# The FFN down projection moved onto the seven-product paired GEMM, accumulating straight into the residual tiles

A Trainium2 kernel in Tile, reviewed for correctness before it was run.

## The reference

~~~python
import math
import jax, jax.numpy as jnp
from jax import lax
import numpy as np
D_MODEL = 2048
BATCH = 1
SEQ = 256
DEPTH = 1
MEM_LEN = 256
ATT_HEADS = 8
HEAD_DIM = 128
ATT_WIDTH = ATT_HEADS * HEAD_DIM
IDX_HEADS = 16
IDX_DIM = 64
TOPK_MAX = 256
Q_BLOCK = 128
POOL_WINDOWS = (2, 4, 8, 16)
N_POOL = len(POOL_WINDOWS)
POOL_GROUP = 128
POOL_WIDTH = N_POOL * POOL_GROUP
MEM_HEADS = 4
MEM_WIDTH = MEM_HEADS * HEAD_DIM
N_BRANCH = 3
D_FF = 5632
ALPHA = (2 * DEPTH) ** 0.25
BETA = (8 * DEPTH) ** -0.25
LN_EPS = 1e-5
SPLIT_SIZES = (ATT_WIDTH, ATT_WIDTH, ATT_WIDTH, IDX_HEADS * IDX_DIM, IDX_DIM, IDX_HEADS, POOL_WIDTH, MEM_WIDTH, N_BRANCH * D_MODEL)
SPLIT_IDX = tuple(int(v) for v in np.cumsum(SPLIT_SIZES)[:-1])
D_IN = int(sum(SPLIT_SIZES))
kernel_name = "hybrid_dsa_pool_mem_macaron_deepnorm"
f32 = jnp.float32
def layer_norm(x, g, b):
    x32 = x.astype(f32)
    mu = jnp.mean(x32, axis=-1, keepdims=True)
    var = jnp.mean(jnp.square(x32 - mu), axis=-1, keepdims=True)
    y = (x32 - mu) * lax.rsqrt(var + LN_EPS) * g.astype(f32) + b.astype(f32)
    return y.astype(x.dtype)
def swiglu(x, w_up, w_down):
    a, u = jnp.split(x @ w_up, 2, axis=-1)
    return (jax.nn.silu(a) * u) @ w_down
def alibi_slopes(n):
    return jnp.exp2(-8.0 * jnp.arange(1, n + 1, dtype=f32) / n)
def dsa_attention(q, k, v, q_idx, k_idx, w_idx):
    B, S = q.shape[0], q.shape[1]
    topk = min(TOPK_MAX, S // 4)
    nb = S // Q_BLOCK
    slopes = alibi_slopes(ATT_HEADS)
    key_pos = jnp.arange(S, dtype=jnp.int32)
    scale = HEAD_DIM ** -0.5
    def blockify(a):
        return a.reshape((B, nb, Q_BLOCK) + a.shape[2:]).swapaxes(0, 1)
    def one_block(args):
        qb, qib, wb, start = args
        q_pos = start + jnp.arange(Q_BLOCK, dtype=jnp.int32)
        causal = key_pos[None, :] <= q_pos[:, None]
        logits = jnp.einsum('bqhd,bsd->bqhs', qib, k_idx, preferred_element_type=f32) * (IDX_DIM ** -0.5)
        wts = wb.astype(f32) * (IDX_HEADS ** -0.5)
        score = jnp.einsum('bqh,bqhs->bqs', wts, jax.nn.relu(logits))
        score = jnp.where(causal[None], score, -jnp.inf)
        _, sel = lax.top_k(score, topk)
        valid = sel <= q_pos[None, :, None]
        k_sel = jax.vmap(lambda a, i: a[i])(k, sel)
        v_sel = jax.vmap(lambda a, i: a[i])(v, sel)
        s = jnp.einsum('bqhd,bqkhd->bqhk', qb, k_sel, preferred_element_type=f32) * scale
        dist = (q_pos[None, :, None] - sel).astype(f32)
        s = s - slopes[None, None, :, None] * dist[:, :, None, :]
        s = jnp.where(valid[:, :, None, :], s, -jnp.inf)
        p = jax.nn.softmax(s, axis=-1).astype(v.dtype)
        return jnp.einsum('bqhk,bqkhd->bqhd', p, v_sel)
    starts = jnp.arange(nb, dtype=jnp.int32) * Q_BLOCK
    out = lax.map(one_block, (blockify(q), blockify(q_idx), blockify(w_idx), starts))
    return out.swapaxes(0, 1).reshape(B, S, ATT_HEADS * HEAD_DIM)
def multiscale_pool(u, w_pool, pool_scale):
    B, S, _ = u.shape
    ug = u.reshape(B, S, N_POOL, POOL_GROUP).astype(f32)
    c = jnp.pad(jnp.cumsum(ug, axis=1), ((0, 0), (1, 0), (0, 0), (0, 0)))
    t = jnp.arange(S)
    outs = []
    for g, w in enumerate(POOL_WINDOWS):
        lo = jnp.maximum(t - w + 1, 0)
        cnt = (t - lo + 1).astype(f32)
        mean = (c[:, t + 1, g] - c[:, lo, g]) / cnt[None, :, None]
        outs.append(mean - ug[:, :, g])
    pooled = jnp.stack(outs, axis=2).astype(u.dtype)
    mixed = jnp.einsum('bsgc,gcd->bsgd', pooled, w_pool)
    return mixed.reshape(B, S, POOL_WIDTH) * pool_scale
def memory_attention(qm, mem, w_mem_kv):
    B, S = qm.shape[0], qm.shape[1]
    kv = (mem @ w_mem_kv).reshape(B, mem.shape[1], 2, MEM_HEADS, HEAD_DIM)
    km, vm = kv[:, :, 0], kv[:, :, 1]
    s = jnp.einsum('bqhd,bmhd->bhqm', qm, km, preferred_element_type=f32) * (HEAD_DIM ** -0.5)
    p = jax.nn.softmax(s, axis=-1).astype(vm.dtype)
    return jnp.einsum('bhqm,bmhd->bqhd', p, vm).reshape(B, S, MEM_WIDTH)
def token_mix(h, mem, w_in, b_gate, w_mem_kv, w_pool, pool_scale, w_br_att, w_br_pool, w_br_mem, w_out):
    B, S, D = h.shape
    z = h @ w_in
    q, k, v, qi, ki, wi, u, qm, gl = jnp.split(z, SPLIT_IDX, axis=-1)
    hd = (B, S, ATT_HEADS, HEAD_DIM)
    a = dsa_attention(q.reshape(hd), k.reshape(hd), v.reshape(hd), qi.reshape(B, S, IDX_HEADS, IDX_DIM), ki, wi)
    p = multiscale_pool(u, w_pool, pool_scale)
    m = memory_attention(qm.reshape(B, S, MEM_HEADS, HEAD_DIM), mem, w_mem_kv)
    gates = jax.nn.sigmoid((gl + b_gate).astype(f32)).astype(h.dtype).reshape(B, S, N_BRANCH, D)
    y = gates[:, :, 0] * (a @ w_br_att) + gates[:, :, 1] * (p @ w_br_pool) + gates[:, :, 2] * (m @ w_br_mem)
    return y @ w_out
def setup_inputs(seed: int = 0) -> dict:
    key = jax.random.key(seed)
    ks = jax.random.split(key, 21)
    L, D = DEPTH, D_MODEL
    def n(k, shape, scale):
        return jax.random.normal(k, shape, jnp.float32) * scale
    return {
        "x": n(ks[0], (BATCH, SEQ, D), 1.0),
        "mem": n(ks[1], (BATCH, MEM_LEN, D), 1.0),
        "w_ffn1_up": n(ks[2], (L, D, 2 * D_FF), D ** -0.5),
        "w_ffn1_down": n(ks[3], (L, D_FF, D), BETA * D_FF ** -0.5),
        "ln1_g": 1.0 + n(ks[4], (L, D), 0.02),
        "ln1_b": n(ks[5], (L, D), 0.02),
        "w_in": n(ks[6], (L, D, D_IN), D ** -0.5),
        "b_gate": n(ks[7], (L, N_BRANCH * D), 0.1),
        "w_mem_kv": n(ks[8], (L, D, 2 * MEM_WIDTH), D ** -0.5),
        "w_pool": n(ks[9], (L, N_POOL, POOL_GROUP, POOL_GROUP), POOL_GROUP ** -0.5),
        "pool_scale": 1.0 + n(ks[10], (L, POOL_WIDTH), 0.02),
        "w_br_att": n(ks[11], (L, ATT_WIDTH, D), ATT_WIDTH ** -0.5),
        "w_br_pool": n(ks[12], (L, POOL_WIDTH, D), POOL_WIDTH ** -0.5),
        "w_br_mem": n(ks[13], (L, MEM_WIDTH, D), MEM_WIDTH ** -0.5),
        "w_out": n(ks[14], (L, D, D), BETA * D ** -0.5),
        "ln2_g": 1.0 + n(ks[15], (L, D), 0.02),
        "ln2_b": n(ks[16], (L, D), 0.02),
        "w_ffn2_up": n(ks[17], (L, D, 2 * D_FF), D ** -0.5),
        "w_ffn2_down": n(ks[18], (L, D_FF, D), BETA * D_FF ** -0.5),
        "ln3_g": 1.0 + n(ks[19], (L, D), 0.02),
        "ln3_b": n(ks[20], (L, D), 0.02),
    }
def reference(x, mem, w_ffn1_up, w_ffn1_down, ln1_g, ln1_b, w_in, b_gate, w_mem_kv, w_pool, pool_scale, w_br_att, w_br_pool, w_br_mem, w_out, ln2_g, ln2_b, w_ffn2_up, w_ffn2_down, ln3_g, ln3_b):
    h = x
    for l in range(DEPTH):
        h = layer_norm(ALPHA * h + 0.5 * swiglu(h, w_ffn1_up[l], w_ffn1_down[l]), ln1_g[l], ln1_b[l])
        mix = token_mix(h, mem, w_in[l], b_gate[l], w_mem_kv[l], w_pool[l], pool_scale[l], w_br_att[l], w_br_pool[l], w_br_mem[l], w_out[l])
        h = layer_norm(ALPHA * h + mix, ln2_g[l], ln2_b[l])
        h = layer_norm(ALPHA * h + 0.5 * swiglu(h, w_ffn2_up[l], w_ffn2_down[l]), ln3_g[l], ln3_b[l])
    return h
_drawn_inputs = setup_inputs
def setup_inputs(seed=0):
    import zlib
    import numpy as np
    out = dict(_drawn_inputs(seed))
    spreads = {}
    factors = {'b_gate': 5.65,
     'pool_scale': 166.624,
     'ln2_g': 2.717,
     'ln2_b': 2.872,
     'ln3_g': 24.785,
     'ln3_b': 24.433,
     'mem': 4.005,
     'ln1_b': 3.775,
     'w_mem_kv': 3.942,
     'w_br_mem': 3.864,
     'w_br_att': 6.968}
    for name, (base, spread) in spreads.items():
        noise = np.random.default_rng([zlib.crc32(name.encode()), seed]).standard_normal(out[name].shape)
        drawn = base * np.exp(spread * noise) if base else spread * noise
        out[name] = __import__('jax').numpy.asarray(drawn.astype(out[name].dtype))
    for name, factor in factors.items():
        out[name] = (out[name] * factor).astype(out[name].dtype)
    return out
~~~

## The kernel before

This version passed the check below.

~~~python
from contextlib import ExitStack, nullcontext
import numpy as np
import concourse.bass as bass
import concourse.tile as tile
from concourse import mybir
from concourse._compat import with_exitstack
F32 = mybir.dt.float32
F32R = mybir.dt.float32r
AF = mybir.ActivationFunctionType
ALU = mybir.AluOpType
AX = mybir.AxisListType
PSUM = bass.MemoryType.PSUM
DRAM = bass.MemoryType.DRAM
P = 128
SEQ = 256
D_MODEL = 2048
D_FF = 5632
KD = D_MODEL // P
KF = D_FF // P
NFF = D_FF // 512
ND = D_MODEL // 512
ATT_HEADS = 8
IDX_HEADS = 16
MEM_HEADS = 4
TOPK = 64
WINDOWS = (2, 4, 8, 16)
ALPHA = 2.0 ** 0.25
EPS = 1e-5
SCALE = P ** -0.5
BIG = 1e38
TAKEN = -3e38
W_CHUNKS = dict(q=(0, 1), k=(2, 3), v=(4, 5), qi=(6, 7), u=(8,), qm=(9,))
GL0 = 10
PAGES = dict(pg=22, gt=6)
TMPS = 8
HIDDEN = ((0, 4), (4, 8), (8, NFF))
class Layer:
    def __init__(self, ctx, tc):
        self.tc, self.nc = tc, tc.nc
        pool = lambda name, **kw: ctx.enter_context(tc.tile_pool(name=name, bufs=1, **kw))
        self.sb = pool("sb")
        self.ps = pool("ps", space=PSUM)
        self.dram = pool("dram", space=DRAM)
        self.n = 0
        self.waiting = []
    def after_mark(self):
        return self.tc.issue_after(self.mark.ins)
    def later(self, stages):
        self.waiting.append(stages)
    def tick(self):
        while self.waiting:
            if next(self.waiting[0], self) is not self:
                return True
            self.waiting.pop(0)
        return False
    def drain(self):
        while self.tick():
            pass
    def tile(self, tag, shape, dt=F32, bufs=1):
        self.n += 1
        return self.sb.tile(shape, dt, name=f"{tag}_{self.n}", tag=tag, bufs=bufs)
    def page(self, dt=F32, tag="pg"):
        return self.tile(tag, [P, 1024], dt, PAGES[tag])
    def pages(self, n, dt=F32R, tags=()):
        return [self.page(dt, tags[i] if i < len(tags) else "pg") for i in range(n)]
    def tmp(self, shape=(P, 512), dt=F32):
        return self.tile("tmp", list(shape), dt, TMPS)
    def acc(self):
        self.n += 1
        return self.ps.tile([P, 512], F32, name=f"acc_{self.n}", tag="ps", bufs=8)
    def tr(self):
        self.n += 1
        return self.ps.tile([P, 512], F32, name=f"tr_{self.n}", tag="ps", bufs=8)
    def split(self, h, l, src):
        self.nc.scalar.copy(h, src)
        self.nc.vector.tensor_sub(l, src, h.bitcast(F32))
    def split_scaled(self, h, l, src, scale):
        self.nc.scalar.activation(h, src, AF.Copy, scale=scale)
        self.nc.vector.scalar_tensor_tensor(l, src, scale, h.bitcast(F32), op0=ALU.mult, op1=ALU.subtract)
    def raw(self, shape=(P, 2, 512)):
        return self.tile("raw", list(shape), F32, 9)
    def load_half(self, src, i):
        raw = self.raw()
        self.nc.sync.dma_start(raw, src[:, 2 * i:2 * i + 2, :])
        return raw
    def halves(self, raw, paged=False):
        if paged:
            h, l = (self.page(F32R).rearrange("p (k n) -> p k n", k=2) for _ in range(2))
        else:
            h = self.tile("wh", [P, 2, 512], F32R, 4)
            l = self.tile("wl", [P, 2, 512], F32R, 4)
        self.split(h, l, raw)
        return h, l
    def load_w(self, src, paged=False, cut=None):
        out = []
        for i in range(2):
            if cut is not None:
                cut(i)
            out.append(self.halves(self.load_half(src, i), paged))
        return out
    def gemm(self, act, w, groups, head=0, tail=0, before=None, cut=None):
        nc = self.nc
        accs = [self.acc(), self.acc()]
        kts = 4 * groups
        def step(tt, kt, wh, wl):
            ah, al = act(kt, tt)
            for i, (a, b) in enumerate(((ah, wh), (ah, wl), (al, wh))):
                nc.tensor.matmul(accs[tt], lhsT=a, rhs=b, start=kt == 0 and i == 0, stop=kt == kts - 1 and i == 2)
        held = []
        for g in range(groups):
            if before is not None:
                before(g)
            ws = self.load_w(w[g], paged=g < head - 2 or groups - tail <= g < groups - 2,
                             cut=cut if g == 0 else None)
            parts = [(4 * g + kk, ws[kk // 2][0][:, kk % 2, :], ws[kk // 2][1][:, kk % 2, :]) for kk in range(4)]
            held += parts
            if g < head - 1 or groups > g + 1 > groups - tail:
                continue
            if g == head - 1 or g >= groups - tail:
                order = [(tt, part) for tt in range(2) for part in held]
            else:
                order = [(tt, part) for part in held for tt in range(2)]
            for tt, part in order:
                step(tt, *part)
            held = []
            self.tick()
        return accs
    def forms(self, hp, lp):
        nc = self.nc
        a = self.page()
        nc.vector.tensor_add(a, hp.bitcast(F32), lp.bitcast(F32))
        q = a.rearrange("p (j k i t) -> p i j k t", j=2, k=2, i=2)
        f = self.page()
        fv = f.rearrange("p (f k t) -> p f k t", f=4, k=2)
        nc.vector.tensor_sub(fv[:, 0], q[:, 1, 0], q[:, 1, 1])
        nc.vector.tensor_sub(fv[:, 1], fv[:, 0], q[:, 0, 0])
        nc.vector.tensor_sub(fv[:, 2], q[:, 0, 0], q[:, 1, 0])
        nc.vector.tensor_add(fv[:, 3], q[:, 0, 1], fv[:, 1])
        h, l = self.page(F32R), self.page(F32R)
        self.split(h, l, f)
        return h, l
    def pair(self, act, forms, w0, w1, groups, take):
        nc = self.nc
        banks, left = {}, {}
        others = range(1, groups)
        def add(bank, lhs, w, close=None):
            fresh = bank not in banks
            if fresh:
                banks[bank] = self.acc()
                left[bank] = {"00": 1, "01": 1, "10": 4, "11": 1}[bank] + 2 * len(others)
            left[bank] -= 1
            for k in range(2):
                ah, al = lhs(k)
                for i, (a, b) in enumerate(((ah, w[0]), (ah, w[1]), (al, w[0]))):
                    nc.tensor.matmul(banks[bank], lhsT=a, rhs=b[:, k, :], start=fresh and k == 0 and i == 0,
                                     stop=(close is not None or left[bank] == 0) and k == 1 and i == 2,
                                     skip_group_check=bank in ("10", "11"))
            if close is not None:
                take(close, banks[bank])
            if left[bank] == 0:
                take(bank, banks[bank])
        def quarter(g, i, j):
            return lambda k: act(4 * g + 2 * j + k, i)
        def form(i):
            return lambda k: tuple(v[:, (2 * i + k) * P:(2 * i + k + 1) * P] for v in forms)
        def whole(g, col, j):
            w = self.halves(self.load_half((w0, w1)[col][g], j))
            for i in range(2):
                add(f"{i}{col}", quarter(g, i, j), w)
        fill = [(g, 1, j) for j in range(2) for g in others]
        def filler():
            if fill:
                whole(*fill.pop(0))
        b00 = self.load_half(w0[0], 0)
        b01 = self.load_half(w1[0], 0)
        s = self.halves(b00)
        nc.vector.tensor_add(b00, b00, b01)
        add("10", quarter(0, 0, 0), s, "1")
        b10 = self.load_half(w0[0], 1)
        s = self.halves(b10)
        add("00", quarter(0, 0, 1), s)
        b11 = self.load_half(w1[0], 1)
        s = self.halves(b00)
        nc.vector.tensor_add(b00, b00, b11)
        add("11", form(0), s, "5")
        filler()
        self.tick()
        s = self.halves(b00)
        nc.vector.tensor_add(b00, b00, b10)
        add("10", form(1), s, "16")
        nc.vector.tensor_add(b01, b01, b11)
        filler()
        s = self.halves(b01)
        add("10", form(2), s, "167")
        filler()
        self.tick()
        s = self.halves(b11)
        add("01", form(3), s)
        filler()
        s = self.halves(b00)
        add("10", quarter(0, 1, 1), s)
        while fill:
            filler()
        self.tick()
        for g in others:
            for j in range(2):
                whole(g, 0, j)
    def act_pages(self, hp, lp):
        def act(kt, tt):
            s = slice((kt % 4) * 256 + tt * P, (kt % 4) * 256 + tt * P + P)
            return hp[kt // 4][:, s], lp[kt // 4][:, s]
        return act
    def transpose4(self, src):
        t = self.tr()
        for i in range(4):
            self.nc.tensor.transpose(t[:, i * P:(i + 1) * P], src[:, i * P:(i + 1) * P], self.ident)
        return t
    @staticmethod
    def part(page, tt):
        return page.rearrange("p (k t) -> p k t", k=4)[:, :, tt * P:(tt + 1) * P]
    def to_feature(self, src, hpage, lpage, tt, scale=None):
        t = self.transpose4(src).rearrange("p (k t) -> p k t", k=4)
        h, l = self.part(hpage, tt), self.part(lpage, tt)
        if scale is None:
            self.split(h, l, t)
        else:
            self.split_scaled(h, l, t, scale)
    def load_split_T(self, src, hp, lp, i, c=slice(0, 1024), paged=False):
        raw = self.page() if paged else self.raw((P, 1024))
        self.nc.scalar.dma_start(raw[:, c], src[:, 4 * i:4 * i + 4, :].rearrange("p k t -> p (k t)")[:, c])
        self.split(hp[i][:, c], lp[i][:, c], raw[:, c])
    def ffn(self, xh, xl, w_up, w_down, resid, g, b, finish, before_last=None, before=None, cut=None,
            filler=None):
        nc = self.nc
        act = self.act_pages(xh, xl)
        norm = Norm(self, resid, g, b)
        forms = None
        def place(ts, ph, pl):
            for tt in range(2):
                self.to_feature(ts[tt], ph, pl, tt)
                yield
        def up(j):
            s = {}
            def take(name, bank):
                if name in ("1", "5", "16", "167"):
                    s[name] = self.tmp()
                    nc.scalar.copy(s[name], bank)
                if name == "16":
                    nc.vector.tensor_sub(s["16"], s["5"], s["16"])
                elif name == "01":
                    nc.vector.tensor_add(s["16"], bank, s["16"])
                elif name == "11":
                    nc.vector.tensor_sub(s["167"], bank, s["167"])
                elif name == "00":
                    nc.vector.tensor_add(s["1"], bank, s["1"])
                elif name == "10":
                    s["10"] = bank
            self.pair(act, forms, w_up[j], w_up[NFF + j], 4, take)
            return (s["1"], s["10"]), (s["16"], s["167"])
        for lo, hi in HIDDEN:
            hh, hl = [], []
            for j in range(lo, hi):
                if j == 0:
                    a = self.gemm(act, w_up[0], 4, head=4 if before is None else 0, before=before, cut=cut)
                    u = self.gemm(act, w_up[NFF], 4)
                    forms = self.forms(xh[0], xl[0])
                else:
                    a, u = up(j)
                ph, pl = self.page(F32R), self.page(F32R)
                ts = [self.tmp(), self.tmp()]
                for tt, t in enumerate(ts):
                    nc.scalar.activation(t, a[tt], AF.Tanh, scale=0.5)
                    nc.vector.scalar_tensor_tensor(t, t, 1.0, a[tt], op0=ALU.add, op1=ALU.mult)
                    nc.vector.scalar_tensor_tensor(t, t, 0.25, u[tt], op0=ALU.mult, op1=ALU.mult)
                self.later(place(ts, ph, pl))
                hh.append(ph)
                hl.append(pl)
            last = hi == NFF
            if lo == 0:
                norm.load()
            if last:
                norm.load_scales()
            w = [w_down[n][lo:hi] for n in range(ND)]
            norm.add(self.act_pages(hh, hl), w, hi - lo, lo == 0, last, before_last,
                     3 if before_last is None else 2)
        norm.finish(finish, filler)
    def project_norm(self, act, w, groups, resid, g, b, finish):
        norm = Norm(self, resid, g, b)
        norm.load()
        norm.load_scales()
        norm.add(act, w, groups, True, True, None, 4)
        norm.finish(finish)
    def norm_to_feature(self, dram):
        def finish():
            hp = self.pages(ND)
            lp = self.pages(ND)
            self.out_pages = (hp, lp)
            def sink(tt, n, zz):
                self.to_feature(zz, hp[n], lp[n], tt)
                self.nc.gpsimd.dma_start(dram[tt * P:(tt + 1) * P, 512 * n:512 * n + 512], zz)
            return sink
        return finish
    def softmax(self, s, src, m):
        nc = self.nc
        st = self.tile("sm", [P, 4], F32, 4)
        nc.vector.tensor_reduce(st[:, 0:1], src, axis=AX.X, op=ALU.max, negate=True)
        nc.scalar.activation(s, src, AF.Exp, bias=st[:, 0:1], accum_out=st[:, 1:2])
        nc.vector.reciprocal(st[:, 2:3], st[:, 1:2])
        nc.vector.tensor_scalar(s, s, st[:, 2:3], None, op0=ALU.mult)
    def mm3(self, out, ah, al, bh, bl, start=True, stop=True):
        for i, (a, b) in enumerate(((ah, bh), (ah, bl), (al, bh))):
            self.nc.tensor.matmul(out, lhsT=a, rhs=b, start=start and i == 0, stop=stop and i == 2)
    def attend_heads(self, heads, qh, ql, kh, kl, vh, vl, oh, ol, base, causal, bias=None):
        nc = self.nc
        o = [None]
        def probabilities(i):
            out = []
            for tt in range(2):
                m = P if causal and tt == 0 else 2 * P
                qs = slice(i * 256 + tt * P, i * 256 + tt * P + P)
                ks = slice(i * 256, i * 256 + m)
                sc = self.tr()
                self.mm3(sc[:, :m], qh[:, qs], ql[:, qs], kh[:, ks], kl[:, ks])
                s = self.tile("s1", [P, 256], F32, 4)
                if bias is not None:
                    dist, msel = bias
                    nc.vector.scalar_tensor_tensor(s[:, :m], dist[:, tt, :m], 2.0 ** -(base + i + 1), sc[:, :m],
                                                   op0=ALU.mult, op1=ALU.add)
                    nc.vector.tensor_tensor(s[:, :m], s[:, :m], msel[:, tt, :m], op=ALU.min)
                    self.softmax(s[:, :m], s[:, :m], m)
                else:
                    self.softmax(s[:, :m], sc[:, :m], m)
                out.append((s, m))
            return out
        def turn(probs):
            pt = self.tr()
            for tt, (s, m) in enumerate(probs):
                for st in range(m // P):
                    c = (st * 2 + tt) * P
                    nc.tensor.transpose(pt[:, c:c + P], s[:, st * P:(st + 1) * P], self.ident)
            ph = self.tile("pt", [P, 2, 256], F32R, 2)
            pl = self.tile("pt", [P, 2, 256], F32R, 2)
            if causal:
                for st in range(2):
                    self.split(ph[:, st, st * P:], pl[:, st, st * P:], pt[:, st * 384:st * 256 + 256])
            else:
                self.split(ph.rearrange("p a t -> p (a t)"), pl.rearrange("p a t -> p (a t)"), pt)
            return ph, pl
        def weigh(i, ph, pl):
            if i % 2 == 0:
                o[0] = self.tr()
            oo = o[0][:, (i % 2) * 256:(i % 2) * 256 + 256]
            for st in range(2):
                t0 = P if causal and st else 0
                vs = slice(st * 512 + i * P, st * 512 + i * P + P)
                self.mm3(oo[:, t0:], vh[:, vs], vl[:, vs], ph[:, st, t0:], pl[:, st, t0:],
                         start=st == 0, stop=st == 1)
            if i % 2:
                c = slice((i - 1) * 256, (i + 1) * 256)
                self.split(oh[:, c], ol[:, c], o[0])
        probs, turned = {}, {}
        for i in range(heads + 2):
            if i >= 2:
                weigh(i - 2, *turned.pop(i - 2))
            if 1 <= i <= heads:
                turned[i - 1] = turn(probs.pop(i - 1))
            if i < heads:
                probs[i] = probabilities(i)
            yield
class Norm:
    def __init__(self, layer, resid, g, b):
        self.layer, self.nc = layer, layer.nc
        self.resid, self.g, self.b = resid, g, b
    def load(self):
        L = self.layer
        self.z = [L.page(tag="gt") for _ in range(ND)]
        for n in range(ND):
            for tt in range(2):
                L.mark = self.nc.gpsimd.dma_start(self.z[n][:, 512 * tt:512 * tt + 512],
                                                  self.resid[tt * P:(tt + 1) * P, 512 * n:512 * n + 512])
    def load_scales(self):
        L = self.layer
        self.gb = [L.page(tag="gt" if i < 2 else "pg") for i in range(ND)]
        with L.after_mark():
            for n in range(ND):
                for i, v in enumerate((self.g, self.b)):
                    L.mark = self.nc.gpsimd.dma_start(
                        self.gb[n][:, 512 * i:512 * i + 512],
                        bass.AP(tensor=v.tensor, offset=v.offset + 512 * n, ap=[[0, P], [1, 512]]))
    def add(self, act, w, groups, first, last, before_last, tail):
        L, nc = self.layer, self.nc
        if last:
            self.stats = [L.tile("stats", [P, ND, 6], F32, 2) for _ in range(2)]
        for n in range(ND):
            end = last and n == ND - 1
            accs = L.gemm(act, w[n], groups, tail=tail if end else 0, before=before_last if end else None)
            for tt in range(2):
                zz = self.z[n][:, 512 * tt:512 * tt + 512]
                if first:
                    nc.vector.scalar_tensor_tensor(zz, zz, ALPHA, accs[tt], op0=ALU.mult, op1=ALU.add)
                else:
                    nc.vector.tensor_add(zz, zz, accs[tt])
                if last:
                    nc.vector.bn_stats(self.stats[tt][:, n, :], zz)
    def finish(self, finish, filler=None):
        L, nc = self.layer, self.nc
        if filler is not None:
            filler()
        sink = finish()
        for tt in range(2):
            with L.tc.high_priority() if filler is None else nullcontext():
                mv = L.tile("mv", [P, 8], F32, 2)
                nc.vector.bn_aggr(mv[:, 0:2], self.stats[tt])
                nc.vector.tensor_scalar(mv[:, 2:3], mv[:, 1:2], EPS, None, op0=ALU.add)
                nc.gpsimd.tensor_tensor(mv[:, 3:4], mv[:, 2:3], L.mhalf, op=ALU.pow)
                nc.vector.scalar_tensor_tensor(mv[:, 4:5], mv[:, 3:4], mv[:, 3:4], mv[:, 2:3],
                                               op0=ALU.mult, op1=ALU.mult)
                nc.vector.tensor_scalar(mv[:, 5:6], mv[:, 4:5], -0.5, 1.5, op0=ALU.mult, op1=ALU.add)
                nc.vector.tensor_mul(mv[:, 6:7], mv[:, 3:4], mv[:, 5:6])
                for n in range(ND):
                    zz = self.z[n][:, 512 * tt:512 * tt + 512]
                    nc.vector.scalar_tensor_tensor(zz, zz, mv[:, 0:1], self.gb[n][:, :512],
                                                   op0=ALU.subtract, op1=ALU.mult)
                    nc.vector.scalar_tensor_tensor(zz, zz, mv[:, 6:7], self.gb[n][:, 512:],
                                                   op0=ALU.mult, op1=ALU.add)
                    sink(tt, n, zz)
@with_exitstack
def layer_kernel(ctx: ExitStack, tc: tile.TileContext, x, xT, memT, up1, down1, w_in, w_kw, b_gate, w_kv, w_pool,
                 pool_scale, br_att, br_pool, br_mem, w_out, up2, down2, ln, consts, band_c, out):
    nc = tc.nc
    L = Layer(ctx, tc)
    L.ident = L.tile("ident", [P, P])
    nc.gpsimd.dma_start(L.ident, consts[:, 2048:2176])
    L.mhalf = L.tile("mhalf", [P, 1])
    nc.gpsimd.memset(L.mhalf, -0.5)
    pscale = L.tile("pscale", [P, 4])
    nc.gpsimd.dma_start(pscale, pool_scale)
    h1_d = L.dram.tile([SEQ, D_MODEL], F32, name="h1_d")
    h2_d = L.dram.tile([SEQ, D_MODEL], F32, name="h2_d")
    xh = L.pages(ND)
    xl = L.pages(ND)
    mem = ([], [])
    def load_mem(g):
        for _ in range(2 if g < 2 else 0):
            for p in mem:
                p.append(L.page(F32R))
            L.load_split_T(memT, *mem, len(mem[0]) - 1)
    def feature_chunk(accs, scale=None):
        ph, pl = L.page(F32R), L.page(F32R)
        ts = [L.tmp(), L.tmp()]
        for tt, t in enumerate(ts):
            if scale is None:
                nc.scalar.copy(t, accs[tt])
            else:
                nc.scalar.activation(t, accs[tt], AF.Copy, scale=scale)
        def place():
            for tt in range(2):
                L.to_feature(ts[tt], ph, pl, tt)
            yield
        L.later(place())
        return ph, pl
    def token_chunk(accs):
        ph, pl = L.page(F32R), L.page(F32R)
        for tt in range(2):
            c = slice(512 * tt, 512 * tt + 512)
            L.split(ph[:, c], pl[:, c], accs[tt])
        return ph, pl
    mem_kv = []
    def mem_gemm(i):
        return (feature_chunk, token_chunk)[i](L.gemm(L.act_pages(*mem), w_kv[i], 4))
    def load_x(g):
        if g:
            L.load_split_T(xT, xh, xl, g, paged=True)
    def load_x0(i):
        L.load_split_T(xT, xh, xl, 0, slice(512 * i, 512 * i + 512), True)
    L.ffn(xh, xl, up1, down1, x, ln[0], ln[1], L.norm_to_feature(h1_d), load_mem, load_x, load_x0,
          lambda: mem_kv.append(mem_gemm(0)))
    hh, hl = L.out_pages
    act = L.act_pages(hh, hl)
    mem_kv.append(mem_gemm(1))
    km, vm = mem_kv
    def proj(name, i=0):
        return L.gemm(act, w_in[W_CHUNKS[name][i]], 4)
    dc = L.page()
    with L.after_mark():
        nc.gpsimd.dma_start(dc, consts[:, :1024])
    dist = dc[:, :512].rearrange("p (a s) -> p a s", a=2)
    cm = dc[:, 512:].rearrange("p (a s) -> p a s", a=2)
    kwh, kwl = L.pages(2), L.pages(2)
    for i in range(2):
        raw = L.raw((P, 1024))
        nc.sync.dma_start(raw, w_kw[:, i, :])
        L.split(kwh[i], kwl[i], raw)
    ki = L.page(F32R)
    nc.vector.memset(ki.bitcast(F32), 0.0)
    kw_ps = L.tr()
    for kt in range(KD):
        c = slice((kt % 8) * P, (kt % 8) * P + P)
        t = slice((kt % 4) * 256, (kt % 4) * 256 + 256)
        L.mm3(kw_ps[:, :256], kwh[kt // 8][:, c], kwl[kt // 8][:, c], hh[kt // 4][:, t], hl[kt // 4][:, t],
              start=kt == 0, stop=kt == KD - 1)
    kw = L.tile("s1", [P, 256], F32, 4)
    nc.scalar.copy(kw, kw_ps[:, :256])
    kwsh, kwsl = L.tile("s1", [P, 256], F32R, 4), L.tile("s1", [P, 256], F32R, 4)
    L.split(kwsh[:64, :], kwsl[:64, :], kw_ps[:64, :256])
    both = L.tile("both", [64, P], F32R)
    for i in range(2):
        nc.vector.tensor_copy(both[:, 64 * i:64 * i + 64], L.ident[:64, :64])
    kb_ps = L.tr()
    for i, v in enumerate((kwsh, kwsl)):
        nc.tensor.matmul(kb_ps[:, 256 * i:256 * i + 256], lhsT=both, rhs=v[:64, :], start=True, stop=True)
    for i in range(2):
        r, c = slice(64 * i, 64 * i + 64), slice(256 * i, 256 * i + 256)
        nc.scalar.copy(ki[r, c], kb_ps[r, :256])
        nc.vector.tensor_copy(ki[r, 512 + 256 * i:768 + 256 * i], kb_ps[r, 256:])
    kih, kil = (ki[:, 512 * i:512 * i + 512].rearrange("p (a s) -> p a s", a=2) for i in range(2))
    wts = L.tile("wts", [P, 2, IDX_HEADS])
    wt_ps = L.tr()
    for tt in range(2):
        nc.tensor.transpose(wt_ps[:, tt * P:tt * P + P], kw[:, tt * P:tt * P + P], L.ident)
        nc.vector.tensor_scalar(wts[:, tt, :], wt_ps[:, tt * P + 64:tt * P + 64 + IDX_HEADS], IDX_HEADS ** -0.5, None,
                                op0=ALU.mult)
    sel = L.page()
    score = sel[:, :512].rearrange("p (a s) -> p a s", a=2)
    msel = sel[:, 512:].rearrange("p (a s) -> p a s", a=2)
    def index_scores(ch, qih, qil):
        for i in range(4):
            for tt in range(2):
                m = P * (tt + 1)
                lg = L.tr()
                qs = slice(i * 256 + tt * P, i * 256 + tt * P + P)
                lgv = lg[:, :2 * m].rearrange("p (a s) -> p a s", a=2)
                L.mm3(lgv, qih[:, qs], qil[:, qs], kih[:, :, :m], kil[:, :, :m])
                rl = L.tmp()
                nc.scalar.activation(rl[:, :2 * m], lg[:, :2 * m], AF.Relu, scale=64 ** -0.5)
                for a in range(2):
                    hd = ch * 8 + i * 2 + a
                    if hd == 0:
                        nc.vector.tensor_scalar(score[:, tt, :m], rl[:, :m], wts[:, tt, 0:1], None, op0=ALU.mult)
                    else:
                        nc.vector.scalar_tensor_tensor(score[:, tt, :m], rl[:, a * m:a * m + m], wts[:, tt, hd:hd + 1],
                                                       score[:, tt, :m], op0=ALU.mult, op1=ALU.add)
            if i % 2:
                yield
    for ch in range(2):
        L.later(index_scores(ch, *feature_chunk(proj("qi", ch))))
    u = token_chunk(proj("u"))
    rc = L.page()
    with L.after_mark():
        nc.gpsimd.dma_start(rc, consts[:, 1024:2048])
    band = [L.page(F32R), L.page(F32R)]
    for i in range(2):
        raw = L.raw((P, 1024))
        with L.after_mark():
            nc.gpsimd.dma_start(raw, band_c[:, i, :])
        nc.vector.tensor_copy(band[i], raw)
    raw = L.tmp()
    with L.after_mark():
        nc.gpsimd.dma_start(raw, w_pool)
    wph, wpl = L.tmp(dt=F32R), L.tmp(dt=F32R)
    L.split(wph, wpl, raw)
    ph, pl = L.page(F32R), L.page(F32R)
    def pooling():
        halves = {}
        for g in range(5):
            if g:
                mx = L.tr()
                L.mm3(mx[:, :256], wph[:, g * P - P:g * P], wpl[:, g * P - P:g * P], *halves.pop(g - 1))
                c = slice(g * 256 - 256, g * 256)
                L.split_scaled(ph[:, c], pl[:, c], mx[:, :256], pscale[:, g - 1:g])
            if g < 4:
                ps = L.tr()
                for st in range(2):
                    for i in range(2):
                        nc.tensor.matmul(ps[:, st * P:256], lhsT=u[i][:, st * 512 + g * P:st * 512 + g * P + P],
                                         rhs=band[st][:, g * 256 + st * P:g * 256 + 256],
                                         start=st == 0 and i == 0, stop=st == 1 and i == 1)
                pooled = L.tile("s1", [P, 256], F32, 4)
                nc.vector.tensor_mul(pooled, ps[:, :256], rc[:, g * 256:g * 256 + 256])
                halves[g] = L.tile("s1", [P, 256], F32R, 4), L.tile("s1", [P, 256], F32R, 4)
                L.split(*halves[g], pooled)
            yield
    L.later(pooling())
    qm = feature_chunk(proj("qm"), SCALE)
    mh, ml = L.page(F32R), L.page(F32R)
    L.later(L.attend_heads(MEM_HEADS, *qm, *km, *vm, mh, ml, 0, False))
    gates = {}
    def gate(c):
        for br in range(3):
            n = br * ND + c
            accs = L.gemm(act, w_in[GL0 + n], 4)
            bg = L.tmp()
            nc.gpsimd.dma_start(bg, bass.AP(tensor=b_gate.tensor, offset=b_gate.offset + 512 * n, ap=[[0, P], [1, 512]]))
            gt = gates[br, c] = L.page(tag="gt")
            for tt in range(2):
                s = gt[:, 512 * tt:512 * tt + 512]
                nc.vector.tensor_add(s, accs[tt], bg)
                nc.scalar.activation(s, s, AF.Tanh, scale=0.5)
    ah, al = L.pages(2), L.pages(2)
    def choose():
        for tt in range(2):
            m = P * (tt + 1)
            work = score[:, tt, :m]
            nc.vector.tensor_tensor(work, work, cm[:, tt, :m], op=ALU.min)
            for r in range(TOPK // 8):
                m8 = L.tile("m8", [P, 8], F32, 2)
                nc.vector.max(m8, work)
                nc.vector.match_replace(work, m8, work, TAKEN)
            nc.vector.tensor_scalar(work, work, -2e38, 2 * BIG, op0=ALU.is_le, op1=ALU.mult)
            nc.vector.scalar_tensor_tensor(msel[:, tt, :m], work, -BIG, cm[:, tt, :m], op0=ALU.add, op1=ALU.min)
    def attend(hf):
        q = feature_chunk(proj("q", hf), SCALE)
        k = feature_chunk(proj("k", hf))
        v = token_chunk(proj("v", hf))
        L.drain()
        if hf == 0:
            choose()
        L.later(L.attend_heads(4, *q, *k, *v, ah[hf], al[hf], 4 * hf, True, (dist, msel)))
    attend(0)
    gate(0)
    attend(1)
    gate(1)
    L.drain()
    yh, yl = [], []
    def branch(c):
        acts = ((L.act_pages(ah, al), br_att, 2), (L.act_pages([ph], [pl]), br_pool, 1),
                (L.act_pages([mh], [ml]), br_mem, 1))
        for br, (a, w, groups) in enumerate(acts):
            accs = L.gemm(a, w[c], groups)
            gt = gates[br, c]
            for tt in range(2):
                s = gt[:, 512 * tt:512 * tt + 512]
                nc.vector.scalar_tensor_tensor(s, s, 1.0, accs[tt], op0=ALU.add, op1=ALU.mult)
        yh.append(L.page(F32R))
        yl.append(L.page(F32R))
        for tt in range(2):
            g = [gates[br, c][:, 512 * tt:512 * tt + 512] for br in range(3)]
            nc.vector.tensor_add(g[0], g[0], g[1])
            nc.vector.tensor_add(g[0], g[0], g[2])
        def place():
            for tt in range(2):
                L.to_feature(gates[0, c][:, 512 * tt:512 * tt + 512], yh[c], yl[c], tt, 0.5)
            yield
        L.later(place())
    branch(0)
    gate(2)
    branch(1)
    gate(3)
    branch(2)
    branch(3)
    L.project_norm(L.act_pages(yh, yl), w_out, 4, h1_d, ln[2], ln[3], L.norm_to_feature(h2_d))
    def finish():
        def sink(tt, n, zz):
            nc.sync.dma_start(out[tt * P:(tt + 1) * P, 512 * n:512 * n + 512], zz)
        return sink
    L.ffn(*L.out_pages, up2, down2, h2_d, ln[4], ln[5], finish)
def _w(a):
    k, n = a.shape
    return np.ascontiguousarray(a.reshape(k // 512, 4, P, n // 512, 512).transpose(3, 0, 2, 1, 4))
def _t(a):
    return np.ascontiguousarray(a.T.reshape(-1, P, a.shape[0]).transpose(1, 0, 2))
def _constants():
    f = np.float32
    pos = np.arange(SEQ)
    dist = pos[None, :] - pos[:, None]
    tiles = lambda a: a.reshape(2, P, SEQ).transpose(1, 0, 2).reshape(P, 2 * SEQ)
    cnt = np.minimum(pos[None, :] + 1, np.array(WINDOWS)[:, None])
    rc = np.broadcast_to((f(1.0) / cnt.astype(f)).reshape(1, -1), (P, 4 * SEQ))
    consts = np.concatenate([tiles(dist).astype(f), tiles(np.where(dist <= 0, BIG, -BIG)).astype(f), rc,
                             np.eye(P, dtype=f)], axis=1)
    band = np.stack([((dist <= 0) & (dist > -w)).T * 1.0 for w in WINDOWS])
    band -= np.eye(SEQ)[None] * cnt[:, None, :]
    band = band.reshape(4, 2, P, SEQ).transpose(2, 1, 0, 3).reshape(P, 2, 4 * SEQ)
    return np.ascontiguousarray(consts, dtype=f), np.ascontiguousarray(band, dtype=f)
def kernel(x, mem, w_ffn1_up, w_ffn1_down, ln1_g, ln1_b, w_in, b_gate, w_mem_kv, w_pool, pool_scale, w_br_att,
           w_br_pool, w_br_mem, w_out, ln2_g, ln2_b, w_ffn2_up, w_ffn2_down, ln3_g, ln3_b):
    import concourse.bacc as bacc
    from concourse.bass_utils import run_bass_kernel_spmd
    consts, band = _constants()
    wi = np.asarray(w_in)[0]
    rows = lambda a: np.ascontiguousarray(a.reshape(KD, P, -1).transpose(1, 0, 2))
    arrays = dict(
        x=np.ascontiguousarray(np.asarray(x)[0]),
        xT=_t(np.asarray(x)[0]),
        memT=_t(np.asarray(mem)[0]),
        up1=_w(np.asarray(w_ffn1_up)[0]),
        down1=_w(np.asarray(w_ffn1_down)[0]),
        w_in=_w(np.concatenate([wi[:, :4096], wi[:, 4176:]], axis=1)),
        w_kw=rows(np.concatenate([wi[:, 4096:4160]] + [wi[:, 4160:4176]] * 4, axis=1)).reshape(P, 2, 1024),
        b_gate=np.ascontiguousarray(np.asarray(b_gate)[0]),
        w_kv=_w(np.asarray(w_mem_kv)[0]),
        w_pool=np.ascontiguousarray(np.asarray(w_pool)[0].transpose(1, 0, 2)).reshape(P, 512),
        pool_scale=np.ascontiguousarray(np.asarray(pool_scale)[0].reshape(4, P).T),
        br_att=_w(np.asarray(w_br_att)[0]),
        br_pool=_w(np.asarray(w_br_pool)[0]),
        br_mem=_w(np.asarray(w_br_mem)[0]),
        w_out=_w(np.asarray(w_out)[0]),
        up2=_w(np.asarray(w_ffn2_up)[0]),
        down2=_w(np.asarray(w_ffn2_down)[0]),
    )
    for n, a in zip(("g1", "b1", "g2", "b2", "g3", "b3"), (ln1_g, ln1_b, ln2_g, ln2_b, ln3_g, ln3_b)):
        arrays[n] = np.ascontiguousarray(np.asarray(a)[0])
    arrays["consts"], arrays["band"] = consts, band
    nc = bacc.Bacc("TRN2", target_bir_lowering=False, num_devices=1)
    aps = {n: nc.dram_tensor(f"in_{n}", a.shape, mybir.dt.from_np(a.dtype), kind="ExternalInput").ap()
           for n, a in arrays.items()}
    out = nc.dram_tensor("out_0", (SEQ, D_MODEL), F32, kind="ExternalOutput").ap()
    with tile.TileContext(nc) as tc:
        layer_kernel(tc, aps["x"], aps["xT"], aps["memT"], aps["up1"], aps["down1"], aps["w_in"], aps["w_kw"], aps["b_gate"], aps["w_kv"], aps["w_pool"], aps["pool_scale"], aps["br_att"],
                     aps["br_pool"], aps["br_mem"], aps["w_out"], aps["up2"], aps["down2"],
                     [aps[n] for n in ("g1", "b1", "g2", "b2", "g3", "b3")], aps["consts"], aps["band"], out)
    r = run_bass_kernel_spmd(nc, [{f"in_{n}": a for n, a in arrays.items()}], core_ids=[0])
    return r.results[0]["out_0"].reshape(1, SEQ, D_MODEL)
~~~

## The change

The down projection of both FFNs now uses the same Winograd-style `pair` routine as the up projection. Two 512-column chunks are computed together, with seven products in place of eight over the first K group of each hidden block. `forms` is built from the first hidden page of the block. A new `take` callback folds each partial product straight into the residual tile `z`, so no temporaries are needed. The last two column chunks of the last block keep the plain `gemm`, which leaves its tail ordering and `before_last` loads as they were.

~~~diff
--- before.py
+++ after.py
@@ -281,9 +281,9 @@
             if last:
                 norm.load_scales()
             w = [w_down[n][lo:hi] for n in range(ND)]
             norm.add(self.act_pages(hh, hl), w, hi - lo, lo == 0, last, before_last,
-                     3 if before_last is None else 2)
+                     3 if before_last is None else 2, self.forms(hh[0], hl[0]))
         norm.finish(finish, filler)
     def project_norm(self, act, w, groups, resid, g, b, finish):
         norm = Norm(self, resid, g, b)
         norm.load()
@@ -386,23 +386,45 @@
                 for i, v in enumerate((self.g, self.b)):
                     L.mark = self.nc.gpsimd.dma_start(
                         self.gb[n][:, 512 * i:512 * i + 512],
                         bass.AP(tensor=v.tensor, offset=v.offset + 512 * n, ap=[[0, P], [1, 512]]))
-    def add(self, act, w, groups, first, last, before_last, tail):
+    def add(self, act, w, groups, first, last, before_last, tail, forms=None):
         L, nc = self.layer, self.nc
         if last:
             self.stats = [L.tile("stats", [P, ND, 6], F32, 2) for _ in range(2)]
-        for n in range(ND):
+        fresh = first
+        def z(n, tt):
+            return self.z[n][:, 512 * tt:512 * tt + 512]
+        def whole(n):
             end = last and n == ND - 1
             accs = L.gemm(act, w[n], groups, tail=tail if end else 0, before=before_last if end else None)
             for tt in range(2):
-                zz = self.z[n][:, 512 * tt:512 * tt + 512]
-                if first:
-                    nc.vector.scalar_tensor_tensor(zz, zz, ALPHA, accs[tt], op0=ALU.mult, op1=ALU.add)
+                if fresh:
+                    nc.vector.scalar_tensor_tensor(z(n, tt), z(n, tt), ALPHA, accs[tt], op0=ALU.mult, op1=ALU.add)
                 else:
-                    nc.vector.tensor_add(zz, zz, accs[tt])
+                    nc.vector.tensor_add(z(n, tt), z(n, tt), accs[tt])
                 if last:
-                    nc.vector.bn_stats(self.stats[tt][:, n, :], zz)
+                    nc.vector.bn_stats(self.stats[tt][:, n, :], z(n, tt))
+        def take(n):
+            begun = set() if fresh else {"00", "01", "10", "11"}
+            def on(name, bank):
+                to = {"1": "00", "5": "01", "16": "01", "167": "11"}.get(name, name)
+                zz = z(n + int(to[1]), int(to[0]))
+                if to not in begun:
+                    nc.vector.scalar_tensor_tensor(zz, zz, ALPHA, bank, op0=ALU.mult,
+                                                   op1=ALU.subtract if name == "167" else ALU.add)
+                    begun.add(to)
+                else:
+                    (nc.vector.tensor_sub if name in ("16", "167") else nc.vector.tensor_add)(zz, zz, bank)
+                if last and name == to:
+                    nc.vector.bn_stats(self.stats[int(to[0])][:, n + int(to[1]), :], zz)
+            return on
+        for n in range(0, ND, 2):
+            if forms is None or last and n == ND - 2:
+                whole(n)
+                whole(n + 1)
+            else:
+                L.pair(act, forms, w[n], w[n + 1], groups, take(n))
     def finish(self, finish, filler=None):
         L, nc = self.layer, self.nc
         if filler is not None:
             filler()
~~~

## The check

The check is the build for the chip, then a run in the instruction-level simulator with its race detector on. The run must end, and the outputs must be finite and agree with the reference within bounds. The ways it can end:

A. it passes
B. a data race: two accesses to the same memory (SBUF, PSUM or DRAM) that nothing orders, a PSUM bank conflict among them
C. a semaphore race: a wait that different increments can meet, or an increment or clear that is not ordered with a wait and can change what the wait sees
D. deadlock or hang: instructions wait on each other for ever, whether the build finds the cycle, the simulator stops, or the run times out
E. NaN or inf turns up in an output or on the way
F. wrong values: finite, but they differ from the reference by more than the check allows
G. a read of memory that was never written or still holds another tile's data, or an access out of bounds
H. the build refuses the kernel: no space, an operand or instruction that the hardware rules do not allow, or a check of the builder such as low-precision accumulation
I. the chip stops the program with an error

## The review, before the run

**Algebra of `take`.** With `f0=A10-A11`, `f1=f0-A00`, `f2=A00-A10`, `f3=A01+f1`, the required outputs are:
- C00 = "1" + "00"
- C01 = "5" − "16" + "01"
- C10 = "10"
- C11 = "11" − "167", where bank "11" already contains product 5

The map `{"1": "00", "5": "01", "16": "01", "167": "11"}` and the two subtracting names reproduce this.

**Fresh start.** "167" closes before "11" for both 3 and 4 groups. It therefore writes `ALPHA*z - bank`, and "11" then adds. ALPHA is applied once per quadrant. `bn_stats` runs only on the final name of each quadrant. Safe.

**Bank counts.** "00", "01" and "11" expect 1+2·len(others) additions and "10" expects 4+2·len(others). The calls match for 3 and 4 groups.

**PSUM.** Banks "10" and "11" are read in mid-accumulation, as `up` already did. The Trainium skill's PSUM page allows a synchronised mid-group read, and Tile orders bank accesses. Each new vector operation has one PSUM input. Four banks per pair fit the eight slots.

**Slots of "pg".** In block (0,4), `xh`/`xl` hold 8, the x forms 2, and hidden pages 0–2 hold 6. The new `a,f,h,l` make 20, and the last hidden pair makes 22 of 22. In the last block, two scale pages are offset by one fewer hidden pair. Raw, wh and wl use is as in `up`. No cycle found.

**Hidden pages: who writes, who reads.** This deserves the least trust. A hidden page is not written where it is allocated. `self.later(place(ts, ph, pl))` defers two stages, one per token half, and each `tick()` runs one. The three `tick()` calls in `pair` clear each earlier page during the next `up(j)`. The last page of a block still has both stages pending when `norm.add` begins. Neither `forms` nor `norm.load` ticks.

The old path was safe. For the first column chunk of a block, `gemm` walks groups in order and ticks after each. With 4 groups there are three ticks before group 3, and with 3 groups there are two ticks before group 2.

`pair` does not walk in that order. Its fillers come from `fill = [(g, 1, j) for j in range(2) for g in others]`. For 4 groups that begins (1,1,0), (2,1,0), (3,1,0). The emission order is:
1. `add("11", form(0), s, "5")`, then filler g=1.
2. `self.tick()`: `place` writes token half 0 of page 3.
3. `add("10", form(1), s, "16")`, then filler g=2.
4. `add("10", form(2), s, "167")`, then filler g=3.
5. `self.tick()`: `place` writes token half 1 of page 3.

Step 4 runs `whole(3, 1, 0)`, which loops `for i in range(2): add(f"{i}{col}", quarter(g, i, j), w)`. With i=1 it reads `act(12, 1)` and `act(13, 1)`, that is columns 128:256 and 384:512 of both page 3 tiles. At that point only `part(page, 0)` has been written, which covers columns k·256 to k·256+127.

The matmul precedes its producer in program order. Tile sees no write to depend on and makes the later split wait for the read. The columns hold what the slot held before: bytes of an earlier page, since about 25 "pg" tiles have passed through 22 slots, or NaN if never written.

This happens in the first block of the first FFN. It recurs in block (4,8). In block (8,11) it comes one filler earlier, because g=2 is the last page and filler 2 also follows a single tick. No `drain()` or extra `tick()` stands in front of `L.pair(...)`. The use in `up` never met this, because its activation pages are complete.

**Forms.** `self.forms(hh[0], hl[0])` reads the first page of the block, which the next `up` fully placed. Safe.

**Numerics.** The split float32r three-pass scheme is the one `up` already uses, so the extra cancellation is comparable. Not a concern.

Chances: A 0.02, B 0.02, C 0.01, D 0.03, E 0.04, F 0.05, G 0.79, H 0.03, I 0.01.

Forecast: G

## The result

The version read memory that it had not written, or went out of bounds.

~~~text
RuntimeError: Attempt to read data for sbuf tensor pg_277_1416 (id: 260) accessed memory that's potentially conflicting with
  - pg_69_391 (line 61, id: 70)
~~~

## The repair

A later version passed the same check. Against the failing version:

~~~diff
--- before.py
+++ after.py
@@ -179,6 +179,7 @@
         b10 = self.load_half(w0[0], 1)
         s = self.halves(b10)
         add("00", quarter(0, 0, 1), s)
+        self.tick()
         b11 = self.load_half(w1[0], 1)
         s = self.halves(b00)
         nc.vector.tensor_add(b00, b00, b11)
~~~

## Why

**The fault.** A hidden page is allocated in the `hi`/`lo` loop but filled later. `self.later(place(ts, ph, pl))` queues two stages, one per token half, and each `tick()` runs one. The last page of a block still has both stages pending when `norm.add` starts. `forms` and `norm.load` do not tick.

For the first column chunk of a block, the old `gemm` walked the groups in order and ticked after each one. With 4 groups, three ticks came before group 3. With 3 groups, two ticks came before group 2.

The change routes the first column pair through `L.pair(act, forms, w[n], w[n + 1], groups, take(n))`. That routine reaches the last group early, because `fill = [(g, 1, j) for j in range(2) for g in others]` begins (1,1,0), (2,1,0), (3,1,0) for 4 groups. The order is:

1. Product "5", then filler g=1.
2. First `self.tick()`: `place` writes token half 0 of page 3.
3. Product "16", filler g=2, product "167", filler g=3.
4. Second `self.tick()`: `place` writes token half 1.

Filler g=3 is `whole(3, 1, 0)`. Its i=1 trip reads `act(12, 1)`, which is columns 128:256 of page 3. Only half 0 is written by then. The matmul stands before its producer in the code, so no dependency makes it wait.

**The tool's message.** `self.n` counts every SBUF and PSUM tile made through `Layer`, so the names can be counted out:

- Tiles up to `xl` take 1–11. The first `gemm`, with its five paged `xT` loads, takes 12–42. The second takes 43–68.
- `self.forms(xh[0], xl[0])` takes 69–72, so `pg_69` is its `a`.
- j=0 takes 73–76. Each `pair` inside `up` takes 64 numbers, and each page pair with its `ts` takes 4. Trip j=3 therefore runs `pair` on 213–276 and names its `ph` 277.

So `pg_277` is the high half of the last hidden page in block (0, 4) of the first FFN. The high tile is named because the first pass multiplies `(ah, wh)`.

The conflict with `pg_69` fits too. Twenty-three "pg" tiles come before 277 in name order, and the four pages of the new `self.forms(hh[0], hl[0])` are first written before it. That makes 27 tiles in 22 slots, so slots have been reused at least five times. Seven of the twenty-three are dead by then: 14, 18, 22, 29, 36, 69 and 70. If fresh slots go first and dead ones are then taken in the order of those names, `pg_277` gets the sixth, `pg_69`. Half 0 overwrote part of that slot, and columns 128:256 still belonged to `pg_69`.

**The repair.** The one added line is `self.tick()` after `add("00", quarter(0, 0, 1), s)`. Half 0 is now placed before product "5" and half 1 before "16". With 4 groups, filler g=3 comes after both. With 3 groups, the last page is first read by the second filler, g=2, which also comes after both. The producers now precede the readers in the code, so the dependencies exist. This is a cure, not a silencing.

It cures the group counts used here, 4, 4 and 3. With 2 groups the first filler would read the last page after a single tick (not run). `up` also gets the extra tick, which only moves the placement of the previous page earlier.

**Not settled.** The run stopped at the first such read. By the code, blocks (4, 8) and (8, 11) and the second FFN have the same fault, but no run shows it. The slot order is inferred.

## On a chip

By the code, yes, though not run: nothing orders the matmul after the split that fills those columns, so it could multiply stale bytes of an earlier page. The products would enter bank "11" of the first column pair of a block, and so rows 128:256 and columns 512:1024 of `z`, as wrong values without an error. This rests on the code alone.

## The review in hindsight

The review found the fault and the letter. The deciding step was to treat the page as written where `place` runs, not where it is allocated, and then to lay the ticks of `pair` against its filler order: "At that point only `part(page, 0)` has been written". It named the right filler, the i=1 trip and the columns, and the message confirms the first block.

One count was loose. It gave "about 25 "pg" tiles" and left open "or NaN if never written". The four pages of the new `forms` call are also first written before the last hidden page, so 27 tiles precede it in 22 slots. That makes a reused slot likely, and the message, which names `pg_69`, settles it.

## What to carry to other kernels

When operands are produced by deferred work, find the statement that runs the write and count the ticks before the first read of each part; the allocation does not say when a part is written. When a consumer is swapped for one that visits its K groups in another order, repeat that count for the operand finished last and for every group count in use. Tile did not make this read wait for a write that stands after it in the code.
